# Ordering at the entry of the feed-forward stage: VectorE's block sums over the normalised activations

A Trainium2 kernel in raw Bass, reviewed for correctness before it was run.

## The reference

~~~python
import math
import jax, jax.numpy as jnp
from jax import lax
import numpy as np
D_MODEL = 1024
BATCH = 1
SEQ = 1024
DEPTH = 1
ATTN_HEADS = 8
ATTN_HEAD_DIM = 64
ATTN_V_DIM = 2 * ATTN_HEAD_DIM
ATTN_WIDTH = ATTN_HEADS * 2 * ATTN_HEAD_DIM
Q_BLOCK = 128
CONV_WIDTH = 512
CONV_K = 3
POOL_WINDOWS = (2, 4, 8, 16)
POOL_GROUP = 128
POOL_WIDTH = POOL_GROUP * len(POOL_WINDOWS)
N_BRANCH = 3
D_FF = -(-8 * D_MODEL // (3 * 256)) * 256
EPS = 1e-6
OFF_Q = 0
OFF_K = OFF_Q + ATTN_WIDTH
OFF_V = OFF_K + ATTN_WIDTH
OFF_CB = OFF_V + ATTN_WIDTH
OFF_CC = OFF_CB + CONV_WIDTH
OFF_CH = OFF_CC + CONV_WIDTH
OFF_POOL = OFF_CH + CONV_WIDTH
OFF_GATE = OFF_POOL + POOL_WIDTH
IN_COLS = OFF_GATE + N_BRANCH * D_MODEL
kernel_name = "hybrid_diffattn_conv_pool_gated"
def rms_norm(x, g):
    xf = x.astype(jnp.float32)
    y = xf * lax.rsqrt(jnp.mean(xf * xf, axis=-1, keepdims=True) + EPS)
    return (y * g.astype(jnp.float32)).astype(x.dtype)
def diff_attention(q, k, v, lam, subln_g, lambda_init):
    b, s = q.shape[0], q.shape[1]
    nb = s // Q_BLOCK
    scale = ATTN_HEAD_DIM ** -0.5
    qb = (q * scale).reshape(b, nb, Q_BLOCK, ATTN_HEADS, 2, ATTN_HEAD_DIM)
    qb = qb.transpose(1, 0, 3, 4, 2, 5)
    kt = k.transpose(0, 2, 3, 1, 4)
    vt = v.transpose(0, 2, 1, 3)
    k_pos = jnp.arange(s)
    def block(args):
        q_blk, i = args
        q_pos = i * Q_BLOCK + jnp.arange(Q_BLOCK)
        sc = jnp.einsum('bhcqd,bhckd->bhcqk', q_blk, kt).astype(jnp.float32)
        causal = k_pos[None, :] <= q_pos[:, None]
        sc = jnp.where(causal, sc, -jnp.inf)
        p = jax.nn.softmax(sc, axis=-1)
        p_diff = p[:, :, 0] - lam * p[:, :, 1]
        return jnp.einsum('bhqk,bhkv->bhqv', p_diff.astype(vt.dtype), vt)
    o = lax.map(block, (qb, jnp.arange(nb)))
    o = rms_norm(o, subln_g) * (1.0 - lambda_init)
    return o.transpose(1, 0, 3, 2, 4).reshape(b, s, ATTN_HEADS * ATTN_V_DIM)
def short_conv(u, w):
    s = u.shape[1]
    up = jnp.pad(u, ((0, 0), (CONV_K - 1, 0), (0, 0)))
    return sum(up[:, j:j + s] * w[j] for j in range(CONV_K))
def multiscale_pool(u, pool_w, pool_scale):
    s = u.shape[1]
    uf = u.astype(jnp.float32)
    cs = jnp.cumsum(uf, axis=1)
    t = jnp.arange(1, s + 1, dtype=jnp.float32)[None, :, None]
    outs = []
    for gi, w in enumerate(POOL_WINDOWS):
        sl = slice(gi * POOL_GROUP, (gi + 1) * POOL_GROUP)
        cg = cs[..., sl]
        prev = jnp.pad(cg, ((0, 0), (w, 0), (0, 0)))[:, :s]
        mean = (cg - prev) / jnp.minimum(t, float(w))
        d = (mean - uf[..., sl]).astype(u.dtype)
        outs.append(jnp.einsum('bsc,cd->bsd', d, pool_w[gi]))
    return jnp.concatenate(outs, axis=-1) * pool_scale
def setup_inputs(seed: int = 0) -> dict:
    key = jax.random.key(seed)
    ks = jax.random.split(key, 24)
    f32 = jnp.float32
    nrm = lambda k, shape, fan_in: jax.random.normal(k, shape, f32) * fan_in ** -0.5
    gain = lambda k, shape: 1.0 + 0.02 * jax.random.normal(k, shape, f32)
    L, D = DEPTH, D_MODEL
    return {
        "x": jax.random.normal(ks[0], (BATCH, SEQ, D), f32),
        "g_pre_mix": gain(ks[1], (L, D)),
        "w_in": nrm(ks[2], (L, D, IN_COLS), D),
        "b_gate": 0.02 * jax.random.normal(ks[3], (L, N_BRANCH * D), f32),
        "lambda_q1": 0.1 * jax.random.normal(ks[4], (L, ATTN_HEAD_DIM), f32),
        "lambda_k1": 0.1 * jax.random.normal(ks[5], (L, ATTN_HEAD_DIM), f32),
        "lambda_q2": 0.1 * jax.random.normal(ks[6], (L, ATTN_HEAD_DIM), f32),
        "lambda_k2": 0.1 * jax.random.normal(ks[7], (L, ATTN_HEAD_DIM), f32),
        "subln_g": gain(ks[8], (L, ATTN_V_DIM)),
        "w_attn_proj": nrm(ks[9], (L, ATTN_WIDTH, D), ATTN_WIDTH),
        "conv_w": nrm(ks[10], (L, CONV_K, CONV_WIDTH), CONV_K),
        "w_conv_proj": nrm(ks[11], (L, CONV_WIDTH, D), CONV_WIDTH),
        "pool_w": nrm(ks[12], (L, len(POOL_WINDOWS), POOL_GROUP, POOL_GROUP), POOL_GROUP),
        "pool_scale": 1.0 + 0.1 * jax.random.normal(ks[13], (L, POOL_WIDTH), f32),
        "w_pool_proj": nrm(ks[14], (L, POOL_WIDTH, D), POOL_WIDTH),
        "w_out": nrm(ks[15], (L, D, D), D),
        "g_post_mix": gain(ks[16], (L, D)),
        "g_pre_ffn": gain(ks[17], (L, D)),
        "w_gate_up": nrm(ks[18], (L, D, 2 * D_FF), D),
        "w_down": nrm(ks[19], (L, D_FF, D), D_FF),
        "g_post_ffn": gain(ks[20], (L, D)),
    }
def reference(x, g_pre_mix, w_in, b_gate, lambda_q1, lambda_k1, lambda_q2, lambda_k2,
              subln_g, w_attn_proj, conv_w, w_conv_proj, pool_w, pool_scale, w_pool_proj,
              w_out, g_post_mix, g_pre_ffn, w_gate_up, w_down, g_post_ffn):
    b, s, d = x.shape
    for l in range(DEPTH):
        xn = rms_norm(x, g_pre_mix[l])
        z = jnp.einsum('bsd,dc->bsc', xn, w_in[l])
        q = z[..., OFF_Q:OFF_K].reshape(b, s, ATTN_HEADS, 2, ATTN_HEAD_DIM)
        k = z[..., OFF_K:OFF_V].reshape(b, s, ATTN_HEADS, 2, ATTN_HEAD_DIM)
        v = z[..., OFF_V:OFF_CB].reshape(b, s, ATTN_HEADS, ATTN_V_DIM)
        lambda_init = 0.8 - 0.6 * math.exp(-0.3 * l)
        lam = (jnp.exp(jnp.sum(lambda_q1[l].astype(jnp.float32) * lambda_k1[l].astype(jnp.float32)))
               - jnp.exp(jnp.sum(lambda_q2[l].astype(jnp.float32) * lambda_k2[l].astype(jnp.float32)))
               + lambda_init)
        y_attn = diff_attention(q, k, v, lam, subln_g[l], lambda_init)
        gb = z[..., OFF_CB:OFF_CC]
        gc = z[..., OFF_CC:OFF_CH]
        hc = z[..., OFF_CH:OFF_POOL]
        y_conv = gb * short_conv(gc * hc, conv_w[l])
        y_pool = multiscale_pool(z[..., OFF_POOL:OFF_GATE], pool_w[l], pool_scale[l])
        gates = jax.nn.sigmoid(z[..., OFF_GATE:] + b_gate[l]).reshape(b, s, N_BRANCH, d)
        merged = (gates[:, :, 0] * jnp.einsum('bsc,cd->bsd', y_attn, w_attn_proj[l])
                  + gates[:, :, 1] * jnp.einsum('bsc,cd->bsd', y_conv, w_conv_proj[l])
                  + gates[:, :, 2] * jnp.einsum('bsc,cd->bsd', y_pool, w_pool_proj[l]))
        mix = jnp.einsum('bsd,de->bse', merged, w_out[l])
        x = x + rms_norm(mix, g_post_mix[l])
        hn = rms_norm(x, g_pre_ffn[l])
        gu = jnp.einsum('bsd,df->bsf', hn, w_gate_up[l])
        hf = jax.nn.silu(gu[..., :D_FF]) * gu[..., D_FF:]
        ff = jnp.einsum('bsf,fd->bsd', hf, w_down[l])
        x = x + rms_norm(ff, g_post_ffn[l])
    return x
_drawn_inputs = setup_inputs
def setup_inputs(seed=0):
    import zlib
    import numpy as np
    out = dict(_drawn_inputs(seed))
    spreads = {}
    factors = {'b_gate': 8.0,
     'lambda_k1': 4.161,
     'lambda_q2': 4.429,
     'subln_g': 6.254,
     'g_post_mix': 3.472,
     'g_pre_ffn': 3.462,
     'g_post_ffn': 18.538,
     'pool_scale': 2.692}
    for name, (base, spread) in spreads.items():
        noise = np.random.default_rng([zlib.crc32(name.encode()), seed]).standard_normal(out[name].shape)
        drawn = base * np.exp(spread * noise) if base else spread * noise
        out[name] = __import__('jax').numpy.asarray(drawn.astype(out[name].dtype))
    for name, factor in factors.items():
        out[name] = (out[name] * factor).astype(out[name].dtype)
    return out
~~~

## The kernel before

This version failed with a data race:

~~~text
RaceCondition: Single-core race (core 0)
READ(hn_76) without proper synchronization with prior op WRITE(hn_76) which is DVE instruction #1039, but this READ is only synchronized with DVE instructions through #1038.
Prior Instruction I-5251 : DVE TensorTensor wait:S[tr_hi]>=191 out=[dt.float32r@hn_76_set+9088:[[16384, 128], [1024, 4], [1, 128]]] in=[dt.float32@ps_set+2048:[[4096, 128], [1, 512]], dt.float32@hn_76_set+896:[[16384, 128], [1024, 4], [1, 128]]] op=AluOpType.subtract  update:S[tr_free0]++1
Current Instruction I-5255 : DVE TensorTensor wait:S[groups_done]>=164 out=[dt.float32@s_raw1_57_set+2048:[[4096, 128], [1, 2048]]] in=[dt.float32@hn_76_set+512:[[16384, 128], [1024, 4], [1, 512]], dt.float32@hn_76_set+8704:[[16384, 128], [1024, 4], [1, 512]]] op=AluOpType.add  update:S[dve_step]++1
~~~

Parts that the change does not touch are left out, as marked.

~~~python
import math
from contextlib import ExitStack, contextmanager
import concourse.bass as bass
from concourse import mybir
F32 = mybir.dt.float32
F32R = mybir.dt.float32r
ALU = mybir.AluOpType
ACT = mybir.ActivationFunctionType
AX_X = mybir.AxisListType.X
P = 128
HALF = 512
EPS = 1e-6
MASKED = -1e30
WINDOWS = (2, 4, 8, 16)
HH, LL = 0, 1
PASSES = ((HH, HH), (HH, LL), (LL, HH))
class Count:
    def __init__(self):
        self.first, self.step, self.turn = 0, 0, 0
    def at(self, plus=0):
        v = self.first + plus
        return self.turn * self.step + v if self.step else v
# ... lines 23 to 47 left out
def build(nc, x, g_pre_mix, w_in, b_gate, lambda_q1, lambda_k1, lambda_q2, lambda_k2, subln_g,
          w_attn_proj, conv_w, w_conv_proj, pool_w, pool_scale, w_pool_proj, w_out, g_post_mix,
          g_pre_ffn, w_gate_up, w_down, g_post_ffn, out):
    _, S, D = x.shape
    HD = lambda_q1.shape[1]
    HV = 2 * HD
    HEADS = w_attn_proj.shape[1] // HV
    CW = conv_w.shape[2]
    CT = CW // P
    KT = D // P
    TT = S // P
    FF = w_down.shape[1]
    FT = FF // P
    FC = FT // 2
    LAMBDA_INIT = 0.8 - 0.6 * math.exp(-0.3 * 0)
    assert S == D == 2 * HALF and KT == TT == HEADS == 8 and HV == P and CT == len(WINDOWS) == 4 and FC == 11
    OFF_Q, OFF_K, OFF_V = 0, D, 2 * D
    OFF_CB = 3 * D
    OFF_CC, OFF_CH, OFF_POOL = OFF_CB + CW, OFF_CB + 2 * CW, OFF_CB + 3 * CW
    OFF_GATE = OFF_POOL + len(WINDOWS) * P
    GROUPS = 2 * TT + 4 * (KT - 1) + 4 * 4 + 6 * CT + 4 * KT + 4 * KT + 2 * TT + 8 + 2 * TT * (FC - 1)
    ctx = ExitStack()
    with ctx:
        def sem(name):
            return ctx.enter_context(nc.semaphore(name))
        BASE = 16512
# ... lines 74 to 76 left out
        RF = R2 + 65536
        RRAW = RF + 32768
        RRING = RRAW + 8192
        RT = RRING + 16384
        RM = RT + 4096
        RC = RM + 4 * 4096 + 32
# ... lines 83 to 92 left out
        S_AT = {3: R1, 2: R1 + 16384, 1: R1 + 32768, 4: R1 + 49152}
# ... lines 94 to 101 left out
        pt = at("pt", [P, 2, 2, TT, P], F32R, R2 + 49152)
        ya = at("ya", [P, 2, HEADS, S], F32R, R2)
        u_pad = at("u_pad", [P, 16 + S], F32, R2)
        sum_a = at("sum_a", [P, 16 + S], F32, R2 + 4160)
# ... lines 106 to 126 left out
        T_SLOTS = ("T3", "B11", "B21", "T2", "T4", "B22", "T1")
# ... lines 128 to 181 left out
        ps = ctx.enter_context(nc.psum_tensor("ps", [P, 8, 512], F32))
        TB = (4, 5)
        U_BANK, PROJ_BANK = 6, 7
        def proj_bank(first, part):
            return (U_BANK, PROJ_BANK)[part % 2] if first else PROJ_BANK
        v_dram = nc.dram_tensor("v_scratch", (S, D), F32).ap()
        y_dram = nc.dram_tensor("y_scratch", (HEADS, P, 2 * S), F32).ap()
        x1_dram = nc.dram_tensor("x1_scratch", (S, D), F32).ap()
        hf_dram = nc.dram_tensor("hf_scratch", (FF, S), F32).ap()
# ... lines 191 to 195 left out
        tr_done = [sem(f"tr_done{i}") for i in range(2)]
        tr_free = [sem(f"tr_free{i}") for i in range(2)]
        tr_hi = sem("tr_hi")
        ident_ready, half_ready, mask_ready = sem("ident_ready"), sem("half_ready"), sem("mask_ready")
# ... lines 200 to 235 left out
        C_ORDER = [((0, 0), (0, 1), (1, 0), (1, 1))] * (KT // 2 - 1) + [((0, 0), (1, 0), (0, 1), (1, 1))]
        QUADS = 2 * (FC - 1)
        BANKS = ((4, 5, 6), (7, 0, 1))
        T_AT = {"T3": 1, "B11": 2, "B21": 3, "T2": 4, "T4": 5, "T1": 6, "B22": 7}
        G_FFN = 2 * TT + 4 * (KT - 1) + 4 * 4 + 6 * CT + 4 * KT + 4 * KT + 2 * TT
# ... lines 241 to 265 left out
        def _(sp):
# ... lines 267 to 286 left out
            for h in range(2):
                load(tile_of(w_in, OFF_K + P * h))
                load(tile_of(w_in, OFF_Q + P * h))
            with turns(sp, (HEADS - 2) // 2, {n: 4}) as it:
                for j in range(2):
                    load(tile_of(w_in, it * (2 * P) + (OFF_K + P * (2 + j))))
# ... lines 293 to 364 left out
        def _(pool):
# ... lines 366 to 435 left out
            def store_y(par, h):
                pool.wait_ge(tr_free[1], heads_out.at(1) * (TT + TT // 2) + TT)
                pool.dma_start(y_dram[bass.ds(h, 1)].rearrange("a p c -> (a p) c"),
                               y_out[:, par].rearrange("p s t -> p (s t)").bitcast(F32)).then_inc(y_stored[par], 16)
# ... lines 440 to 453 left out
            head(0, 0, first=True)
            with turns(pool, (HEADS - 2) // 2, {t: 16, step: 32, heads_in: 2, heads_out: 2}) as it:
                head(1, it * 2 + 1)
                head(0, it * 2 + 2)
            head(1, HEADS - 1, last=True)
            norm(6)
            norm(7)
            store_y(1, HEADS - 1)
            for b in range(2):
                pool.wait_ge(y_stored[b], 16 * HEADS // 2)
            pool.wait_ge(gates_first, 2)
            for h in range(HEADS):
                pool.dma_start(ya[:, :, h, :].bitcast(F32), y_dram[h].rearrange("p (s t) -> p s t", s=2))\
                    .then_inc(y_landed, 16)
# ... lines 468 to 494 left out
            pool.wait_ge(groups_done, G_FFN)
            pool.wait_ge(tr_free[0], TT + HEADS * TT + 4)
            pool.wait_ge(tr_free[1], TT + HEADS * (TT + TT // 2) + 4)
            def whole(dst, kh, half):
                s = slice(HALF * half, HALF * (half + 1))
# ... lines 500 to 502 left out
            whole(s_raw[4][:, HH], 1, 0)
            pool.wait_ge(tr_free[1], TT + HEADS * (TT + TT // 2) + TT)
            whole(s_raw[1][:, HH], 1, 1)
            pool.wait_ge(s_summed, 3)
# ... lines 507 to 530 left out
        def _(act):
# ... lines 532 to 602 left out
            def first_gates():
                act.wait_ge(diff_ready, HEADS * TT)
                act.wait_ge(small_landed, 16 * 5)
                act.wait_ge(proj_lo, p.at())
# ... lines 607 to 685 left out
            for i in range(TT):
                step_of(0, i, first=True)
            with turns(act, (HEADS - 2) // 2, {n: 4, r: 4, p: 8, t: 16, tr[0]: 16, tr[1]: 24, heads_in: 2, heads_out: 2}):
                for par in (1, 0):
                    for i in range(TT):
# ... lines 691 to 703 left out
            gates_half(3, 1)
            act.wait_ge(tr_free[1], TT + HEADS * (TT + TT // 2))
            with turns(act, (KT - 4) // 2, {n: 2, r: 2, g: 4}) as it:
                for j in range(2):
# ... lines 708 to 935 left out
        def _(dve):
# ... lines 937 to 955 left out
            def transposed_lo(b, buf, blocks=4):
                dve.wait_ge(tr_hi, trs.at(1))
                lo(buf(LL), ps[:, TB[b], 0:P * blocks].rearrange("p (k t) -> p k t", t=P), buf(HH))\
                    .then_inc(tr_free[b], 1)
                trs.next()
            def x_rows(i):
# ... lines 962 to 1075 left out
            for i in range(TT):
                step_of(0, i, first=True)
            with turns(dve, (HEADS - 2) // 2, {n: 4, r: 4, p: 8, t: 16, trs: 40, step: 48, heads_in: 2}):
                for par in (1, 0):
                    for i in range(TT):
# ... lines 1081 to 1142 left out
                for half in range(2):
                    wait_evacuated(dve, g, -2)
                    dve.wait_ge(groups_done, g.at(1))
                    dve.tensor_tensor(conv_in[:, 2 + HALF * half:2 + HALF * (half + 1)], ps[:, g.slot(4), :],
                                      conv_c[:, HALF * half:HALF * (half + 1)], ALU.mult)\
                        .then_inc(evacuated[g.slot(4)], 1)
                    g.next()
                for half in range(2):
                    wait_evacuated(dve, g, half - 2)
                if c == 0:
                    pool_out(3)
                did(dve.tensor_scalar(conv_sum[:, :], conv_in[:, 0:S], conv_k[:, 0, c:c + 1], None, ALU.mult))
                for k in (1, 2):
                    did(dve.scalar_tensor_tensor(conv_sum[:, :], conv_in[:, k:k + S], conv_k[:, k, c:c + 1],
                                                 conv_sum[:, :], ALU.mult, ALU.add))
                split_next()
                for half in range(2):
                    dve.wait_ge(groups_done, g.at(1))
                    wait_for(dve, yc_hi, 2 * c)
                    s = slice(HALF * half, HALF * (half + 1))
                    dve.tensor_tensor(y_raw[:, s], ps[:, g.slot(4), :], conv_sum[:, s], ALU.mult)\
                        .then_inc(evacuated[g.slot(4)], 1)
                    g.next()
                for half in range(2):
                    dve.wait_ge(yc_hi, 2 * c + half + 1)
                    s = slice(HALF * half, HALF * (half + 1))
                    lo(yc[:, LL, c, s], y_raw[:, s], yc[:, HH, c, s]).then_inc(yc_lo, 1)
            with turns(dve, KT // 4, {n: 6, r: 6, g: 16}) as it:
                for j in range(2):
                    for i in range(2):
                        split_next()
                        g.next(2)
                    split_next()
                    for i in range(2):
                        for half in range(2):
                            dve.wait_ge(groups_done, g.at(1))
                            bank = g.slot(4)
                            s = slice(HALF * half, HALF * (half + 1))
                            dve.tensor_tensor(gated[:, half, :], gate[:, i, s], ps[:, bank, :], ALU.mult)\
                                .then_inc(evacuated[bank], 1)
                            wait_evacuated(dve, g)
                            m = merged[:, bass.ds(it * 4 + (2 * j + i), 1), s].rearrange("p a t -> p (a t)")
                            dve.tensor_tensor(m, m, gated[:, half, :], ALU.add)
                            g.next()
            def merged_lo(i):
                slot = r.slot(2)
                dve.wait_ge(m_hi, r.at(1 - m_first))
                lo(ring[:, slot, LL, :].rearrange("p (k t) -> p k t", t=P), merged[:, :, bass.ds(i * P, P)],
                   ring[:, slot, HH, :].rearrange("p (k t) -> p k t", t=P)).then_inc(m_lo, 1)
                r.next()
            with turns(dve, KT // 2, {n: 2, r: 2, g: 4}):
                for j in range(2):
                    split_next()
                    g.next(2)
            for m2 in range(KT // 2):
                if m2 < KT // 2 - 1:
                    split_next()
                for j, (m1, half) in enumerate(C_ORDER[m2]):
                    if j in (1, 2):
                        k = 2 * m2 + j - 1
                        split(lambda s: w_o[:, s, :, P * k:P * (k + 1)], cols=P)
                    if m2 == KT // 2 - 1 and j == 3:
                        m_first = r.first
                        merged_lo(0)
                    dve.wait_ge(groups_done, g.at(1))
                    m, s = 2 * m2 + m1, slice(HALF * half, HALF * (half + 1))
                    dve.tensor_tensor(gate_c[:, m, s], gate_c[:, m, s], ps[:, g.slot(4), :], ALU.mult)\
                        .then_inc(evacuated[g.slot(4)], 1)
                    wait_evacuated(dve, g)
                    dve.tensor_tensor(merged[:, m, s], merged[:, m, s], gate_c[:, m, s], ALU.add)\
                        .then_inc(merged_ready, 1)
                    g.next()
            tile = Count()
            def hn_lo(i):
                for b in range(2):
                    transposed_lo(b, lambda s: hn[:, s, 4 * b:4 * b + 4, bass.ds(i * P, P)])
            def residual(b, i, first=False, last=False):
                if not last:
                    merged_lo(i + 1)
                if not first:
                    dve.wait_ge(tr_done[1], tile.at(tr_first))
                dve.wait_ge(rstd_ready, tile.at() * 2 + (TT + 1))
                for half in range(2):
                    s = slice(HALF * half, HALF * (half + 1))
                    dve.scalar_tensor_tensor(row[:, s], ps[:, g.slot(4), :], rstd[:, b, 1:2], g_post_mix_b[:, s],
                                             ALU.mult, ALU.mult).then_inc(evacuated[g.slot(4)], 1)
                    g.next()
                for half in range(2):
                    wait_evacuated(dve, g, half - 2)
                dve.wait_ge(x_landed[b], tile.rounds(2, TT) * 16)
                dve.tensor_tensor(x1[:, b, :], x1[:, b, :], row[:, :], ALU.add).then_inc(x1_ready, 1)
                if not first:
                    hn_lo(i - 1)
                if last:
                    split_next()
                dve.wait_ge(rstd_ready, tile.at() * 2 + (TT + 2))
                dve.wait_ge(x1_ready, tile.at(1))
                dve.scalar_tensor_tensor(row[:, :], x1[:, b, :], rstd[:, b, 2:3], g_pre_ffn_b[:, :],
                                         ALU.mult, ALU.mult).then_inc(hn_rows, 1)
                tile.next()
            tr_first = TT + HEADS * (TT + TT // 2)
            dve.wait_ge(g2_landed, 32)
            residual(0, 0, first=True)
            with turns(dve, (TT - 2) // 2, {r: 2, g: 4, tile: 2, trs: 4}) as it:
                residual(1, it * 2 + 1)
                residual(0, it * 2 + 2)
            split_next()
            residual(1, TT - 1, last=True)
            hn_lo(TT - 1)
            def hidden(half, newer):
                wait_evacuated(dve, g, -newer)
                dve.wait_ge(groups_done, g.at(1))
                s = slice(HALF * half, HALF * (half + 1))
                dve.tensor_tensor(hf_raw[:, s], silu[:, s], ps[:, g.slot(4), :], ALU.mult)\
                    .then_inc(evacuated[g.slot(4)], 1)
                g.next()
            pr, quad, chunk = Count(), Count(), Count()
            sums_n, t_n = Count(), Count()
            def t_sum(name, b):
                if name in ("T2", "T4"):
                    dve.wait_ge(t_summed, sums_n.at())
                in0, in1, op = {"T3": (corner(pair[b], "B22"), corner(pair[b], "B12"), ALU.subtract),
                                "T2": (t_raw["T3"][:, :, :], corner(pair[b], "B11"), ALU.add),
                                "T4": (corner(pair[b], "B21"), t_raw["T2"][:, :, :], ALU.subtract),
                                "T1": (corner(pair[b], "B12"), corner(pair[b], "B11"), ALU.subtract)}[name]
                dve.tensor_tensor(t_raw[name][:, :, :], in0, in1, op).then_inc(t_summed, 1)
                sums_n.next()
            def t_lo_of(name, b):
                dve.wait_ge(t_hi, t_n.at(1))
                src = t_raw[name][:, :, :] if name in t_raw else corner(pair[b], name)
                lo(t_op[name][:, LL], src, t_op[name][:, HH]).then_inc(t_lo, 1)
                t_n.next()
            def combine(kind, c, half, bank, kept, n_copy, n_combined):
                dve.wait_ge(copied, quad.at() * 3 + n_copy)
                if kind == 0:
                    dve.tensor_tensor(gated_part(c, half), ps[:, bank, :], kept[:, :], ALU.add).then_inc(combined, 1)
                    return
                dve.tensor_tensor(up_sum[:, :], ps[:, bank, :], kept[:, :], ALU.add).then_inc(combined, 1)
                dve.wait_ge(combined, quad.at() * 3 + n_combined)
                wait_for(dve, hf_stored[2 * c + half], chunk.at() * 16)
                dve.wait_ge(silu_ready, chunk.at() * 3 + n_combined)
                dve.tensor_tensor(hidden_part(c, half), up_sum[:, :], gated_part(c, half), ALU.mult)\
                    .then_inc(hidden_ready, 1)
            def last_up(product):
                dve.wait_ge(products_done, product)
                dve.wait_ge(last_gate_read, chunk.at())
                wait_for(dve, hf_stored[2], chunk.at(-1) * 16)
                dve.tensor_tensor(hidden_part(1, 0), ps[:, BANKS[1][0], :], gated_part(1, 0), ALU.mult)\
                    .then_inc(hidden_ready, 1)
            def ff_quad(kind, first=False, last=False):
                alpha, beta, gamma = BANKS[kind]
                t_lo_of("T1", kind)
                if not last:
                    dve.wait_ge(pair_landed[1 - kind], quad.rounds(2, 3) * 16)
                    t_sum("T3", 1 - kind)
                t_lo_of("B22", kind)
                if not last:
                    t_lo_of("T3", 1 - kind)
                if kind == 0 and not first:
                    last_up(pr.at(after(first, "P3 before")))
                if first:
                    dve.wait_ge(first_stored, 32)
                dve.wait_ge(products_done, pr.at(after(first, "P2")))
                combine(kind, 0, 0, gamma, a1_copy, 2, 1)
                if not last:
                    t_sum("T2", 1 - kind)
                    t_lo_of("B11", 1 - kind)
                    t_lo_of("B21", 1 - kind)
                    t_sum("T4", 1 - kind)
                    t_lo_of("T2", 1 - kind)
                else:
                    split_down(lambda s: w_d[:, 0, s, 0, :])
                    split_down(lambda s: w_d[:, 0, s, 1, :])
                dve.wait_ge(products_done, pr.at(after(first, "P4")))
                combine(kind, 0, 1, beta, a2_copy, 3, 2)
                if not last:
                    t_sum("T1", 1 - kind)
                    t_lo_of("T4", 1 - kind)
                else:
                    split_down(lambda s: hf_tile(0, s, 0))
                dve.wait_ge(products_done, pr.at(after(first, "P5")))
                combine(kind, 1, 1, alpha, b1_copy, 1, 3)
                if last:
                    split_down(lambda s: hf_tile(0, s, 1))
                if kind == 1:
                    chunk.next()
                pr.next(6 if first else 7)
                quad.next()
            def split_down(buf):
                slot = n.slot(2)
                dve.wait_ge(w_hi, n.at(1))
                src, dst = raw_down[:, slot, :], buf(LL)
                lo(dst, src if len(dst.shape) == 2 else src.rearrange("p (a c) -> p a c", a=2), buf(HH))\
                    .then_inc(w_lo, 1)
                n.next()
            def s_lo_of(kept, n_hi):
                dve.wait_ge(s_hi, n_hi)
                lo(s_op[kept][:, LL], s_raw[kept][:, LL], s_op[kept][:, HH]).then_inc(s_lo, 1)
            g.next()
            dve.wait_ge(groups_done, G_FFN)
            did(dve.tensor_tensor(s_raw[1][:, LL], hn[:, HH, 0:4, HALF:S].bitcast(F32),
                                  hn[:, LL, 0:4, HALF:S].bitcast(F32), ALU.add))
            dve.wait_ge(s_added, 1)
            dve.tensor_tensor(s_raw[3][:, LL], s_raw[2][:, HH], s_raw[1][:, LL], ALU.subtract).then_inc(s_summed, 1)
            dve.wait_ge(s_summed, 1)
            dve.wait_ge(s_added, 3)
            dve.tensor_tensor(s_raw[1][:, LL], s_raw[1][:, LL], s_raw[1][:, HH], ALU.add).then_inc(s_summed, 1)
            hidden(0, 1)
            split_next()
            dve.wait_ge(s_summed, 2)
            dve.tensor_tensor(s_raw[2][:, LL], s_raw[1][:, LL], s_raw[2][:, HH], ALU.subtract).then_inc(s_summed, 1)
            s_lo_of(3, 1)
            g.next()
            hidden(1, 1)
            wait_evacuated(dve, g, -1)
            dve.sem_inc(first_ready, 2)
            split_next()
            dve.wait_ge(pair_landed[0], 16)
            for b in range(2):
                dve.wait_ge(x1_stored[b], 16 * TT // 2)
            t_sum("T3", 0)
            t_sum("T2", 0)
            t_sum("T4", 0)
            t_sum("T1", 0)
            s_lo_of(1, 2)
            s_lo_of(2, 3)
            t_lo_of("T3", 0)
            t_lo_of("B11", 0)
            s_lo_of(4, 4)
            g.next(2)
            dve.wait_ge(first_stored, 16)
            hidden(0, 2)
            t_lo_of("B21", 0)
            t_lo_of("T2", 0)
            t_lo_of("T4", 0)
            hidden(1, 2)
            for half in range(2):
                wait_evacuated(dve, g, half - 2)
            dve.sem_inc(first_ready, 2)
            ff_quad(0, first=True)
            ff_quad(1)
            with turns(dve, FC - 3, {pr: 14, quad: 2, chunk: 1, sums_n: 8, t_n: 14}):
                for kind in range(2):
                    ff_quad(kind)
            ff_quad(0)
            ff_quad(1, last=True)
            last_up(7 * QUADS)
            def prepared(par, part):
                split_down((lambda s: w_d[:, par, s, part, :]) if part < 2 else (lambda s: hf_tile(par, s, part - 2)))
            def add_down(par, first=False):
                for i in range(TT):
                    for half in range(2):
                        dve.wait_ge(groups_done, g.at(1))
                        f = ff_sum[:, i, HALF * half:HALF * (half + 1)]
                        if first:
                            done = dve.tensor_copy(f, ps[:, g.slot(4), :])
                        else:
                            done = dve.tensor_tensor(f, f, ps[:, g.slot(4), :], ALU.add)
                        done.then_inc(evacuated[g.slot(4)], 1)
                        g.next()
                    if i % 2 == 0:
                        prepared(1 - par, i // 2)
            add_down(0, first=True)
            with turns(dve, (FC - 3) // 2, {n: 8, g: 4 * TT}):
                for par in (1, 0):
                    add_down(par)
            for part in range(4):
                prepared(0, part)
            def finish(i):
                b = i % 2
                dve.wait_ge(rstd_ready, 3 * TT + i + 1)
                did(dve.scalar_tensor_tensor(ff_sum[:, i, :], ff_sum[:, i, :], rstd[:, b, 3:4], g_post_ffn_b[:, :],
                                             ALU.mult, ALU.mult))
                dve.tensor_tensor(out_t[:, i, :].rearrange("p (a c) -> p a c", a=2), x1_tile(i),
                                  ff_sum[:, i, :].rearrange("p (a c) -> p a c", a=2), ALU.add)\
                    .then_inc(out_ready, 1)
            for i in range(TT):
                for half in range(2):
                    dve.wait_ge(groups_done, g.at(1))
                    f = ff_sum[:, i, HALF * half:HALF * (half + 1)]
                    dve.tensor_tensor(f, f, ps[:, g.slot(4), :], ALU.add).then_inc(evacuated[g.slot(4)], 1)
                    g.next()
                if i == 0:
                    dve.wait_ge(g3_landed, 16)
                    dve.wait_ge(x1_landed, 16 * TT)
                else:
                    finish(i - 1)
            finish(TT - 1)
        @block.tensor
        def _(pe):
            n, r, g, p = Count(), Count(), Count(), Count()
            tr = [Count(), Count()]
            def job_weights():
                pe.wait_ge(w_lo, n.at(1))
                n.next()
            def group(operands, weights=None, midway=None):
                bank = g.slot(4)
                if g.first >= 4:
                    wait_evacuated(pe, g, -4)
                pairs = list(operands)
                for i, (lhs, rhs) in enumerate(pairs):
                    if midway and i == len(pairs) // 2:
                        midway()
                    if weights is not None and i % (2 * len(PASSES)) == 0:
                        pe.wait_ge(w_lo, weights + i // (2 * len(PASSES)) + 1)
                    last = pe.matmul(ps[:, bank, :], lhs, rhs, start=i == 0, stop=i == len(pairs) - 1)
                last.then_inc(groups_done, 1)
                g.next()
            def transpose_rows(b, src, blocks=4):
                wait_for(pe, tr_free[b], tr[b].at())
                for k in range(blocks):
                    last = pe.transpose(ps[:, TB[b], P * k:P * (k + 1)], src[:, P * k:P * (k + 1)], ident[:, :])
                last.then_inc(tr_done[b], 1)
                tr[b].next()
            def job(moving, cols=P, blocks=KT, order=None):
                job_weights()
                slot = r.slot(2)
                w = ring[:, slot].rearrange("p s (k c) -> p s k c", c=cols)
                for m, half in order or [(m, half) for m in range(cols // P) for half in range(2)]:
                    group((w[:, a, k, P * m:P * (m + 1)], moving[:, b, k, HALF * half:HALF * (half + 1)])
                          for k in range(blocks) for a, b in PASSES)
                r.next()
            def half_job(moving, half):
                if half == 0:
                    job_weights()
                slot = r.slot(2)
                group((ring[:, slot, a, P * k:P * (k + 1)], moving[:, b, k, HALF * half:HALF * (half + 1)])
                      for k in range(KT) for a, b in PASSES)
                if half == 1:
                    r.next()
            def x_transposed(i):
                pe.wait_ge(rows_ready, i + 1)
                for b in range(2):
                    transpose_rows(b, xs_tile[:, i % 2, HALF * b:HALF * (b + 1)])
            pe.wait_ge(ident_ready, 1)
            x_transposed(0)
            for i in range(TT):
                if 0 < i < TT - 1:
                    x_transposed(i + 1)
                for b in range(2):
                    pe.wait_ge(tr_free[b], i + 1)
                for half in range(2):
                    if (i, half) == (0, 1):
                        x_transposed(1)
                    group(((xn[:, a, k, P * i:P * (i + 1)], w_v[:, b, k, HALF * half:HALF * (half + 1)])
                           for k in range(KT) for a, b in PASSES), weights=4 * half if i == 0 else None)
            n.next(KT)
            t = Count()
            heads_v = Count()
            def proj_part(which, part, first=False):
                half, ks = part // 2, range(4 * (part % 2), 4 * (part % 2) + 4)
                if part == 0:
                    job_weights()
                if part % 2 == 0:
                    wait_for(pe, proj_lo, p.at(-1 if first else 0))
                for k in ks:
                    for a, b in PASSES:
                        last = pe.matmul(ps[:, proj_bank(first, half), :], ring[:, which, a, P * k:P * (k + 1)],
                                         xn[:, b, k, HALF * half:HALF * (half + 1)],
                                         start=(k == 0 and (a, b) == PASSES[0]),
                                         stop=(k == KT - 1 and (a, b) == PASSES[-1]))
                if part % 2 == 1:
                    last.then_inc(proj_done, 1)
                    p.next()
            def scores(par, i):
                wait_for(pe, exp_done, t.at() * 2)
                for chunk in range(i // 4 + 1):
                    w = min(HALF, P * (i + 1) - HALF * chunk)
                    for n_pass, (a, b) in enumerate(PASSES):
                        for c in range(2):
                            rows = slice(HD * c, HD * (c + 1))
                            last = pe.matmul(ps[:, 2 * c + chunk, 0:w], qt[rows, par, a, P * i:P * (i + 1)],
                                             kt[rows, par, b, HALF * chunk:HALF * chunk + w],
                                             start=n_pass == 0, stop=n_pass == 2)
                last.then_inc(scores_done, 1)
            def diff_transposed(i):
                pe.wait_ge(diff_ready, t.at())
                for b in range(i // 4 + 1):
                    blocks = min(4, i + 1 - 4 * b)
                    transpose_rows(b, diff[:, i % 2, HALF * b:HALF * b + P * blocks], blocks)
            def weighted_values(par, i, newer):
                if i == 0:
                    pe.wait_ge(v_lo, heads_v.at(1))
                    heads_v.next()
                for b in range(i // 4 + 1):
                    pe.wait_ge(tr_free[b], tr[b].at(-newer[b]))
                wait_for(pe, u_ready, t.at(-2))
                for k in range(i + 1):
                    pe.matmul(ps[:, U_BANK, 0:2 * HV], pt[:, i % 2, HH, k, :], vh[:, par, :, k, :],
                              start=k == 0, stop=k == i, skip_group_check=True)
                    last = pe.matmul(ps[:, U_BANK, 0:HV], pt[:, i % 2, LL, k, :], vh[:, par, HH, k, :],
                                     start=False, stop=k == i, skip_group_check=True)
                last.then_inc(pv_done, 1)
            def y_transposed(i):
                pe.wait_ge(y_ready, t.at(-3))
                transpose_rows(1, y_row[:, i % 2, :], 1)
            def step_of(par, i, lag=0, first=False, last=False):
                if not lag:
                    if i == 0:
                        pe.wait_ge(proj_lo, p.at(-1))
                    if i == 4:
# ... lines 1544 to 1550 left out
                if lag == 1:
                    pe.wait_ge(exp_done, 2 * HEADS * TT)
                    half_job(xn, 0)
                if not lag:
# ... lines 1555 to 1565 left out
            for i in range(TT):
                step_of(0, i, first=True)
            with turns(pe, (HEADS - 2) // 2, {n: 4, p: 8, t: 16, tr[0]: 16, tr[1]: 24, heads_v: 2}):
                for par in (1, 0):
                    for i in range(TT):
                        step_of(par, i)
            for i in range(TT):
                step_of(1, i)
            r.next(2 * HEADS + 2)
            step_of(0, 0, lag=1)
            step_of(0, 1, lag=2)
# ... lines 1577 to 1581 left out
            with turns(pe, (KT - 4) // 2, {n: 2, r: 2, g: 4}):
                for j in range(2):
                    job(xn)
            pe.wait_ge(y_landed, 16 * HEADS)
            with turns(pe, KT // 2, {n: 2, r: 2, g: 4}):
                for j in range(2):
# ... lines 1588 to 1645 left out
            for b in range(2):
                pe.wait_ge(tr_free[b], tr[b].at())
            gate_or_up(0, 1)
            gate_or_up(1, 1)
# ... lines 1650 to 1737 left out
_INS = ["x", "g_pre_mix", "w_in", "b_gate", "lambda_q1", "lambda_k1", "lambda_q2", "lambda_k2", "subln_g",
        "w_attn_proj", "conv_w", "w_conv_proj", "pool_w", "pool_scale", "w_pool_proj", "w_out", "g_post_mix",
        "g_pre_ffn", "w_gate_up", "w_down", "g_post_ffn"]
def kernel(**inputs):
# ... lines 1742 to 1747 left out
    for name in _INS:
        a = _np.ascontiguousarray(inputs[name])
        arrays[f"in_{name}_dram"] = a
        args.append(nc.dram_tensor(f"in_{name}_dram", a.shape, _mybir.dt.from_np(a.dtype), kind="ExternalInput").ap())
    shape = arrays["in_x_dram"].shape
    args.append(nc.dram_tensor("out_0_dram", shape, _mybir.dt.float32, kind="ExternalOutput").ap())
# ... lines 1754 to 1757 left out
~~~

## The change

The feed-forward stage multiplies in 2×2 blocks with shared operand sums, and VectorE forms the first of these, `s_raw[1][:, LL]`, from the high and low parts of `hn`. The change makes VectorE wait on `tr_free[0]` for all eight low-part writes of k-tiles 0 to 3 before it reads them. The engine's own last write to k-tiles 0 to 3 of `hn` has then landed when the sum starts. GpSimd's matching sums already wait on the same pair of counters.

~~~diff
--- before.py
+++ after.py
@@ -1339,8 +1339,9 @@
                 dve.wait_ge(s_hi, n_hi)
                 lo(s_op[kept][:, LL], s_raw[kept][:, LL], s_op[kept][:, HH]).then_inc(s_lo, 1)
             g.next()
             dve.wait_ge(groups_done, G_FFN)
+            dve.wait_ge(tr_free[0], TT + HEADS * TT + TT)
             did(dve.tensor_tensor(s_raw[1][:, LL], hn[:, HH, 0:4, HALF:S].bitcast(F32),
                                   hn[:, LL, 0:4, HALF:S].bitcast(F32), ALU.add))
             dve.wait_ge(s_added, 1)
             dve.tensor_tensor(s_raw[3][:, LL], s_raw[2][:, HH], s_raw[1][:, LL], ALU.subtract).then_inc(s_summed, 1)
~~~

## The check

The check is the build for the chip, then a run in the instruction-level simulator with its race detector on. The run must end, and the outputs must be finite and agree with the reference within bounds. The ways it can end:

A. it passes
B. a data race: two accesses to the same memory (SBUF, PSUM or DRAM) that nothing orders, a PSUM bank conflict among them
C. a semaphore race: a wait that different increments can meet, or an increment or clear that is not ordered with a wait and can change what the wait sees
D. deadlock or hang: instructions wait on each other for ever, whether the build finds the cycle, the simulator stops, or the run times out
E. NaN or inf turns up in an output or on the way
F. wrong values: finite, but they differ from the reference by more than the check allows
G. a read of memory that was never written or still holds another tile's data, or an access out of bounds
H. the build refuses the kernel: no space, an operand or instruction that the hardware rules do not allow, or a check of the builder such as low-precision accumulation
I. the chip stops the program with an error

## The review, before the run

**The reported pair.** The writer is `lo(...)` in `transposed_lo`, called from `hn_lo(TT - 1)` with b=0, and it increments `tr_free[0]`. The reader is the first sum after `G_FFN`. Both run on VectorE, and `groups_done` says nothing about that last write. Program order is not enough: the Trainium skill's VectorE page says that a same-engine read-after-write needs a semaphore.

**Does the new value name that write?** `tr_free[0]` counts the following:
- x transposes: 8.
- Diff transposes into bank 4: one per row tile per head, 64. This matches `tr[0]: 16` per two heads.
- y transposes: none, because `transpose_rows(1, ...)` uses only b=1.
- hn transposes: 8.

The total is 80, and `TT + HEADS * TT + TT` = 8+64+8 = 80. The value is the final total, so no subset of increments can meet it. The last increment belongs to instruction #1039, the one named in the report. The report's `tr_hi>=191` agrees: 16+96+64+16 = 192, with b=0 of the last tile at 191.

**Is one counter enough?** The sum reads k-tiles 0:4, tokens 512 to 1023. The low operand covers elements 8704 to 12287 of the `hn` row. The b=1 write of the last tile starts at 8192+4096+896 = 13184, so `tr_free[1]` is not needed. The high operand comes from the engine that signals `tr_hi`, and VectorE waited for 191 before #1039.

**Deadlock.** All the VectorE calls behind the 80 precede the wait in its own program, and they do not depend on later work. The wait adds no cycle.

**Destination.** `s_raw[1]` lies at R1+32768. `groups_done >= G_FFN` is 16+28+16+24+32+32+16 = 164, which covers the last output-projection group. The earlier tenant of R1 is not shown. It is probably `w_o`, whose matmuls would have ended by then.

**GpSimd's sums.** The half-0 blocks wait for +4 on both counters, and the block at k-half 1, token-half 1 waits for 8+96+8 = 112 on `tr_free[1]`. These counts are right.

**The chain after the sum.**
- `did(...)` appears to complete the first sum before it is read again.
- `s_added >= 1` covers `s_raw[2][:, HH]`.
- `s_summed >= 1` protects `s_raw[1][:, LL]` before it is overwritten, and `s_added >= 3` covers its other operand.
- `s_summed >= 2` precedes the sum into `s_raw[2][:, LL]`.
- `wait_evacuated(dve, g, -1)` after `hidden(1, 1)` covers these sums before the later low-part writes.

**Feed-forward counts.**
- First chunk: `g.next()`, `hidden(0, 1)`, `g.next()`, `hidden(1, 1)`, then `g.next(2)` and two `hidden` calls. This makes 8 groups.
- Block chunks: 1+8+1 = 10. Loop steps of 14 products, 8 sums and 14 low parts match two `ff_quad` calls.
- Products: 6+19·7 = 139, plus the last one, gives `7 * QUADS` = 140.
- Down projection: 1+8+1 = 10 rounds of 16 groups over 11 prepared chunks. The last round presumably takes two chunks.

**Least trust.** `s_lo_of(2, 3)` appears to rewrite `s_raw[2][:, LL]` in place. GpSimd waits for `s_summed >= 3` and then probably reads the same bytes to form `s_raw[4]`. VectorE waits only for `s_hi >= 3`. The order therefore depends on whether the code that raises `s_hi` to 3 first waits for GpSimd's sum, and that code is left out. If it waits only for `s_summed >= 3`, a write-after-read race remains. The failing run stopped before this point, so it gives no evidence about it.

**Numerics and build.** Neither arithmetic nor addresses change. The added instruction is an ordinary wait.

The repair itself is exact. What remains is the unseen part of the stage that the earlier run never reached.

A 0.62, B 0.23, C 0.02, D 0.04, E 0.01, F 0.05, G 0.01, H 0.01, I 0.01

Forecast: A

## The result

The version failed with a data race.

~~~text
RaceCondition: Single-core race (core 0)
WRITE(s_op2_52) without proper synchronization with prior op READ(s_raw2_56) which is Pool instruction #350, but this WRITE is only synchronized with Pool instructions through #349.
Prior Instruction I-1242 :  PL TensorTensor wait:S[s_added]>=2 out=[dt.float32@s_raw4_58_set+2048:[[4096, 128], [1, 2048]]] in=[dt.float32@s_raw4_58_set:[[4096, 128], [1, 2048]], dt.float32@s_raw2_56_set+2048:[[4096, 128], [1, 2048]]] op=AluOpType.subtract  update:S[s_added]++1
Current Instruction I-5291 : DVE TensorTensor wait:S[s_hi]>=3 out=[dt.float32r@s_op2_52_set+2048:[[4096, 128], [1, 2048]]] in=[dt.float32@s_raw2_56_set+2048:[[4096, 128], [1, 2048]], dt.float32@s_op2_52_set:[[4096, 128], [1, 2048]]] op=AluOpType.subtract  update:S[s_lo]++1
~~~

## The repair

A later version passed the same check. Against the failing version:

~~~diff
--- before.py
+++ after.py
@@ -1271,18 +1271,19 @@
                 dve.wait_ge(t_hi, t_n.at(1))
                 src = t_raw[name][:, :, :] if name in t_raw else corner(pair[b], name)
                 lo(t_op[name][:, LL], src, t_op[name][:, HH]).then_inc(t_lo, 1)
                 t_n.next()
             def combine(kind, c, half, bank, kept, n_copy, n_combined):
                 dve.wait_ge(copied, quad.at() * 3 + n_copy)
                 if kind == 0:
                     dve.tensor_tensor(gated_part(c, half), ps[:, bank, :], kept[:, :], ALU.add).then_inc(combined, 1)
                     return
+                wait_for(dve, hidden_ready, chunk.at() * 4 + (n_combined - 1))
                 dve.tensor_tensor(up_sum[:, :], ps[:, bank, :], kept[:, :], ALU.add).then_inc(combined, 1)
                 dve.wait_ge(combined, quad.at() * 3 + n_combined)
                 wait_for(dve, hf_stored[2 * c + half], chunk.at() * 16)
                 dve.wait_ge(silu_ready, chunk.at() * 3 + n_combined)
                 dve.tensor_tensor(hidden_part(c, half), up_sum[:, :], gated_part(c, half), ALU.mult)\
                     .then_inc(hidden_ready, 1)
             def last_up(product):
                 dve.wait_ge(products_done, product)
                 dve.wait_ge(last_gate_read, chunk.at())
@@ -1360,18 +1361,19 @@
             split_next()
             dve.wait_ge(pair_landed[0], 16)
             for b in range(2):
                 dve.wait_ge(x1_stored[b], 16 * TT // 2)
             t_sum("T3", 0)
             t_sum("T2", 0)
             t_sum("T4", 0)
             t_sum("T1", 0)
             s_lo_of(1, 2)
+            dve.wait_ge(s_added, 4)
             s_lo_of(2, 3)
             t_lo_of("T3", 0)
             t_lo_of("B11", 0)
             s_lo_of(4, 4)
             g.next(2)
             dve.wait_ge(first_stored, 16)
             hidden(0, 2)
             t_lo_of("B21", 0)
             t_lo_of("T2", 0)
~~~

## Which parts matter

Each of these was run through the same check:

- only the part of the repair at lines 1280 to 1280 (from `dve.tensor_tensor(up_sum[:, :], ps[:, bank, :], kept[:, :], ALU.add).t`) of the failing version: failed with a data race, as before
- only the part of the repair at lines 1369 to 1369 (from `s_lo_of(2, 3)`) of the failing version: failed with a data race ("RaceCondition: Single-core race (core 0) / WRITE(up_sum_103) without proper synchronization with prior op READ(up_sum_103) which is DVE instruction #1090, but this WRITE is only synchronized with DVE instructions through #1089. / Prior Instruction I-5375 : DVE TensorTensor wait:S[silu_ready]>=2 out=[dt.float32@hf_out_104_set+512:[[2048, 128], [1, 512]]] in=[dt.float32@up_sum_103_set:[[512, 128], [1, 512]], dt.float32@gated_ff_123_set+512:[[2048, 128], [1, 512]]] op=AluOpType.mult  update:S[hidden_ready]++1")

## Why

**The fault.** VectorE overwrites a block sum that GpSimd may still be reading. The overwrite comes from this pair:

`dve.wait_ge(s_hi, n_hi)`
`lo(s_op[kept][:, LL], s_raw[kept][:, LL], s_op[kept][:, HH]).then_inc(s_lo, 1)`

For `s_lo_of(2, 3)` the tool prints the output as `s_op2_52_set+2048` and the first input as `s_raw2_56_set+2048`. It reports a write to one name against a read of the other, so the two share memory. The low part is formed in place over the sum.

**Order of events.**
1. VectorE raises `s_summed` three times: for `s_raw[3][:, LL]`, for the updated `s_raw[1][:, LL]`, and for `s_raw[2][:, LL]`.
2. The third sum has at least two consumers. VectorE's low-part instruction reads it after `s_hi>=3`. Pool instruction #350 subtracts it from the first half of `s_raw4` and then raises `s_added`.
3. Before the overwrite, the only `s_added` waits in VectorE's printed program are for 1 and 3. #350 must be a later increment than the third, since otherwise `dve.wait_ge(s_added, 3)` would have covered it. The tool agrees that VectorE is synchronised "only … through #349".
4. `s_hi>=3` carries no edge from #350. Whatever raises `s_hi` can finish while GpSimd is still reading.

**The change under test.** Its wait on `tr_free[0]` removed the earlier `hn_76` race, because the run now stops at a later instruction. It neither causes nor hides the new report. That read-then-overwrite was already in the kernel, behind the first failure.

**The repair.** `dve.wait_ge(s_added, 4)` before `s_lo_of(2, 3)` removes the reported race. The tool shows `update:S[s_added]++1` on #350 itself, so the wait is met only when that read has completed. Because the repaired version passes, #350 is covered by the fourth increment. This is a real ordering edge, so it cures the race.

**A second race.** The runs of parts show that this wait alone is not enough, because the kernel then fails on `up_sum`. Prior instruction #1090 is the multiply in `combine` with `silu_ready>=2`. Since `chunk.at() * 3 + n_combined` equals 2, that is chunk 0 with `n_combined` 2. VectorE had waited on `combined`, which covers the sum before the multiply, presumably #1089, but not the multiply.

The next write of `up_sum` is `combine(kind, 1, 1, alpha, b1_copy, 1, 3)`. The VectorE code between the two is `t_sum("T1", 1 - kind)`, which has no wait, and `t_lo_of("T4", 1 - kind)`. After it come waits on `products_done` and `copied`. None of these names #1090. Between the first and second combines, by contrast, `t_sum("T4", 1 - kind)` waits for VectorE's own T2 sum, which follows the first multiply.

The added `wait_for(dve, hidden_ready, chunk.at() * 4 + (n_combined - 1))` names the previous multiply. There are four increments per chunk: three in `combine` and one in `last_up`. The wait is therefore 2 for the third combine of chunk 0. It waits on VectorE's own earlier work, so it adds no cycle.

With only this line, the kernel "failed with a data race, as before". Both lines are needed, and they address separate races.

**Not settled.** The lines that raise `s_hi`, and those around Pool #350, are left out. The printed message for `up_sum` does not show the current instruction. Identifying it as the third combine rests on code order.

## On a chip

The reported race can do harm on a chip: the Trainium skill's architecture page says that engines run as independent processors and that unsynchronised access to the same memory is a real hazard, so GpSimd could read low parts where it expects the sum and spoil `s_raw4`. How often the timing would allow it is not shown. For the second race, a VectorE write after a VectorE read, nothing shown settles whether the chip would go wrong.

## The review in hindsight

The review named the exact place and mechanism of the first failure, and then chose another letter. It wrote that VectorE "waits only for `s_hi >= 3`" and "If it waits only for `s_summed >= 3`, a write-after-read race remains." It gave B 0.23 and forecast A. The deciding lines on the other engines are left out, so the missing edge could not be proved. Still, VectorE's printed code held no wait on `s_added` beyond 3 before an in-place overwrite of a buffer that it suspected GpSimd of reading.

A second flaw lies in printed code. Under "Feed-forward counts" the review matched the loop steps of products, sums and low parts and the total of products, and never asked what frees `up_sum` between two `combine` calls.

`combine` writes `up_sum`, waits on `combined` for that write, multiplies out of it, and returns. A trace from the second call to the third meets no wait that names the multiply. `t_sum` waits only when it forms T2 or T4. That was a concrete reason for B before any run, and the run with only the `s_added` wait failed there.

The work on the changed line held up: 8+64+8 = 80 was right, and the earlier race did not return.

## What to carry to other kernels

When a repair removes the first race that a checker reports, treat everything after that instruction as untested, because the earlier run stopped there. For a buffer rewritten in place, list every engine that reads the old value and find a wait on each reader's own completion; a semaphore from one consumer does not by itself order another. For a scratch buffer reused on one engine, check that a wait or an explicit drain covers the last read and not only the write before it, since the race detector requires that order even within an engine such as VectorE.
